# A change to a kernel

A Trainium2 kernel in raw Bass. Each change is traced through the code before it is run; then its result is given, and at the end why.

## The inputs

From the reference program:

~~~python
D_MODEL = 1024
BATCH = 1
SEQ = 512
DEPTH = 2
DEC_BATCH = 1
DEC_SEQ = 64
PAST_LEN = 512
CHUNK = 64
N_META = 16
Q_BLOCK = 128
N_EVEN = (DEPTH + 1) // 2
N_ODD = DEPTH // 2
HG_HEADS = 4
HG_DK = 128
HG_DV = 128
HG_QK = HG_HEADS * HG_DK
HG_VO = HG_HEADS * HG_DV
FOX_HEADS = 4
FOX_DH = 128
FOX_W = FOX_HEADS * FOX_DH
FOX_FORGET_INIT = 2.0
EVEN_IN = 2 * HG_QK + 2 * HG_VO + 3 * FOX_W + FOX_HEADS
EVEN_OUT = HG_VO + FOX_W
MLA_HEADS = 8
MLA_Q_LORA = 512
MLA_KV_LORA = 256
MLA_NOPE = 128
MLA_ROPE = 64
MLA_V = 128
ODD_IN = MLA_Q_LORA + MLA_KV_LORA + MLA_ROPE
ROPE_BASE = 10000.0
N_EXPERTS = 16
N_GROUPS = 4
EXPERTS_PER_GROUP = N_EXPERTS // N_GROUPS
TOP_K = 2
D_EXPERT = 256
ALPHA = (2 * DEPTH) ** 0.25
BETA = (8 * DEPTH) ** -0.25
LN_EPS = 1e-5
RMS_EPS = 1e-6
kernel_name = 'hybrid_streaming_encoder_step'
~~~

The reference program's inputs, by name, type and shape:

~~~text
x_prompt: float32 [1, 512, 1024]
x_sample: float32 [1, 64, 1024]
state_hgrn2: float32 [1, 1, 4, 128, 128]
cache_fox_k: float32 [1, 1, 512, 4, 128]
cache_fox_v: float32 [1, 1, 512, 4, 128]
cache_fox_logf: float32 [1, 1, 512, 4]
cache_mla_ckv: float32 [1, 1, 512, 256]
cache_mla_kpe: float32 [1, 1, 512, 64]
meta_tokens: float32 [16, 1024]
even_w_in: float32 [1, 1024, 3588]
hg_lb_logits: float32 [3, 512]
hg_norm_g: float32 [1, 4, 128]
fox_forget_bias: float32 [1, 4]
even_w_out: float32 [1, 1024, 1024]
mla_w_in: float32 [1, 1024, 832]
mla_q_norm_g: float32 [1, 512]
mla_kv_norm_g: float32 [1, 256]
mla_w_uq: float32 [1, 512, 1536]
mla_w_uk: float32 [1, 256, 8, 128]
mla_w_uv: float32 [1, 256, 8, 128]
mla_w_out: float32 [1, 1024, 1024]
ln_mix_g: float32 [2, 1024]
ln_mix_b: float32 [2, 1024]
ln_ffn_g: float32 [2, 1024]
ln_ffn_b: float32 [2, 1024]
router_w: float32 [1024, 16]
router_bias: float32 [16]
moe_w_gate: float32 [2, 16, 1024, 256]
moe_w_up: float32 [2, 16, 1024, 256]
moe_w_down: float32 [2, 16, 256, 1024]
~~~

## The kernel

This version passes the check below. Parts that the changes do not touch are left out, as marked.

~~~python
from contextlib import ExitStack
import numpy as np
import concourse.bass as bass
from concourse import mybir
F32 = mybir.dt.float32
BF16 = mybir.dt.bfloat16
I32 = mybir.dt.int32
ALU = mybir.AluOpType
ACT = mybir.ActivationFunctionType
AX = mybir.AxisListType.X
D = 1024
KD = D // 128
SEQ, NS, NM, PAST = 512, 64, 16, 512
TILES = [128, 128, 128, 128, NS + NM]
NT = len(TILES)
TOK = sum(TILES)
PAD = 128 * NT
META0 = SEQ + NS
HH, FH, MH = 4, 4, 8
# ... lines 20 to 42 left out
def shape_constants():
# ... lines 44 to 49 left out
    reset[:, 0:SEQ:128] = 0
    reset[:, SEQ] = 0
    reset[:, META0] = 0
    parts["reset"] = reset
    pos = np.zeros((NT, 128), np.float32)
    for i in range(4):
        pos[i] = NM + 128 * i + np.arange(128)
    pos[4, :NS] = PAST + np.arange(NS)
    pos[4, NS:NS + NM] = np.arange(NM)
# ... lines 59 to 63 left out
    valid[NS + NM:, 4] = 0
# ... lines 65 to 80 left out
    parts["m_past"] = np.broadcast_to(np.where(s < NS, 0, NEG), (128, PAST))
    same = (s < NS) == (c80 < NS)
# ... lines 83 to 93 left out
class Signal:
    def __init__(self, sem, keys, step=1):
        self.sem = sem
        self.at = {k: (n + 1) * step for n, k in enumerate(keys)}
# ... lines 98 to 102 left out
        self.eng, self.sem, self.n = eng, sem, 0
# ... lines 104 to 113 left out
def build_step(nc, const_where, consts, a, o):
    (y_prompt, y_sample, hg_prompt, fk_prompt, fv_prompt, flf_prompt, ckv_prompt, kpe_prompt,
     hg_sample, fk_sample, fv_sample, flf_sample, ckv_sample, kpe_sample) = o
    x_rows = [nc.dram_tensor(f"x_rows{s}", [TOK, D], F32).ap() for s in range(3)]
    sums = nc.dram_tensor("forget_sums", [FH, PAST + TOK], F32).ap()
    y_all = nc.dram_tensor("y_rows", [NSLOTS, D], F32).ap()
    y_rows = [y_all, y_all]
    ctx = ExitStack()
    with ctx:
        def sb(name, shape, dt=F32):
            return ctx.enter_context(nc.sbuf_tensor(name, shape, dt))
        def sem(name):
            return ctx.enter_context(nc.semaphore(name))
        def signal(name, keys, step=1):
            return Signal(sem(name), keys, step)
# ... lines 129 to 145 left out
        xr = sb("xr", [128, 2, D])
        rb = sb("rb", [128, 2, D])
        lng = sb("lng", [128, 2, D])
# ... lines 149 to 151 left out
        ARENA = 23808
        arena = sb("arena", [128, ARENA])
        cursor = [0]
        def col(n):
            c = cursor[0]
            cursor[0] += n
            assert cursor[0] <= 704
            return small[:, c:c + n]
        psum = [ctx.enter_context(nc.psum_tensor(f"pair{p}", [128, 1024], F32)) for p in range(4)]
        class Region:
            def __init__(self, start=0):
                self.n = start
            def take(self, words):
                v = arena[:, self.n:self.n + words]
                self.n += words
                assert self.n <= ARENA, self.n
                return v
        r0 = Region()
        fq = r0.take(4 * TOK).rearrange("p (h t) -> p h t", h=4)
        KCOL = NM + TOK
        fkT = r0.take(4 * KCOL).rearrange("p (h t) -> p h t", h=4)
# ... lines 173 to 175 left out
        qk = r0.take(2 * 2 * PAD).rearrange("p (b s t) -> p b s t", b=2, s=2)
        bn = r0.take(2 * 2 * PAD).rearrange("p (b s t) -> p b s t", b=2, s=2)
        qe = r0.take(2 * PAD).rearrange("p (b t) -> p b t", b=2)
        kd = r0.take(2 * PAD).rearrange("p (b t) -> p b t", b=2)
        gbuf = r0.take(2 * NL * 128).rearrange("p (b l t) -> p b l t", b=2, l=NL)
        am = lng[:, 0, :]
        junk = lng[:, 1, :]
        asb = r0.take(2 * 128).rearrange("p (b t) -> p b t", b=2)
        kdT = r0.take(2 * 128).rearrange("p (b t) -> p b t", b=2)
        og = r0.take(2 * 128).rearrange("p (b t) -> p b t", b=2)
        sp_ = r0.take(4 * 128).rearrange("p (h t) -> p h t", h=4)
        ss_ = r0.take(4 * 128).rearrange("p (h t) -> p h t", h=4)
        fks = r0.take(NT * 512).rearrange("p (b n) -> p b n", b=NT)
        lfpart = rb[:, 0, 0:TOK]
        ft = rb[:, :, :].rearrange("p b n -> p (b n)")[:, 0:3 * PAD].rearrange("p (b t) -> p b t", b=3)
        hgn = xr[:, 0, 0:512]
        consts_in = arena[:, 0:n_all - n_f32]
        r1 = Region(hg_start)
        fv = r1.take(NT * 512).rearrange("p (i n) -> p i n", i=NT)
        kpT = r1.take(4 * PAST).rearrange("p (h t) -> p h t", h=4)
        vp = r1.take(4 * 512).rearrange("p (j n) -> p j n", j=4)
        nfb = r1.take(FH * 2 * 592).rearrange("p (h s t) -> p h s t", h=FH, s=2)
        lf = r1.take(PAST + TOK)
        ff = r1.take(PAST + TOK)
        l1, l2 = xr[:, 1, 0:TOK], r1.take(TOK)
        ATT = 2 * 592 + 2 * 640
        r1.n = max(r1.n, ARENA - ATT)
        probs = [r1.take(592), r1.take(592), rb[:, 0, 0:592]]
        probs_own = rb[:, 1, 0:592]
# ... lines 205 to 211 stand in the diff
        qpT = r2.take(4 * TOK).rearrange("p (k t) -> p k t", k=4)
        qnT = r2.take(4 * TOK).rearrange("p (k t) -> p k t", k=4)
        knT = r2.take(4 * KCOL).rearrange("p (k t) -> p k t", k=4)
        mv_ = r2.take(5 * 512).rearrange("p (j n) -> p j n", j=5)
        yg_at = 5792
        assert yg_at + 2 * NT * D <= r2.n
        cvb = r2.take(2 * 256).rearrange("p (b n) -> p b n", b=2)
        cvo = cvb[:, 0, :]
        r3 = Region(r2.n)
        cqb = r2.take(2 * 512).rearrange("p (b n) -> p b n", b=2)
        kpb = r2.take(2 * 128).rearrange("p (b n) -> p b n", b=2)
        qpb = r2.take(2 * 512).rearrange("p (b n) -> p b n", b=2)
        squares = arena[:, r2.n - 2 * 512:r2.n]
        qa = r3.take(2 * 4 * NS).rearrange("p (c h t) -> p c h t", c=2, h=4)
        qm = r3.take(2 * MH * NM).rearrange("p (c h t) -> p c h t", c=2, h=MH)
        o_all = r3.take(2 * MH * TILES[4]).rearrange("p (c h t) -> p c h t", c=2, h=MH)
        assert r3.n <= r2.n
        ckpv = r2.take(4 * KVL).rearrange("p (j n) -> p j n", j=4)
        r3 = Region(r2.n)
        kpst = r2.take(4 * 128).rearrange("p (j n) -> p j n", j=4)
        qrd = r3.take(4 * 128).rearrange("p (k s) -> p k s", k=4)
        qrm = r3.take(MH * NM)
        cvp = r3.take(KVL)
        assert max(r2.n, r3.n) <= ARENA - ATT
        rtmp = arena[:, ARENA - 1024:ARENA].rearrange("p (b n) -> p b n", b=4)
        r4 = Region()
        wexp = r4.take(6 * SLOT)
        xg = r4.take(2 * D).rearrange("p (b n) -> p b n", b=2)
        xgT = r4.take(2 * D).rearrange("p (b k n) -> p b k n", b=2, k=KD)
        lpart = xg[:, 0, 0:TOK]
        yb = r4.take(2 * D).rearrange("p (b n) -> p b n", b=2)
        eg = r4.take(2 * 256).rearrange("p (b n) -> p b n", b=2)
        hb = r4.take(2 * 256).rearrange("p (b n) -> p b n", b=2)
        hT = r4.take(2 * 256).rearrange("p (b n) -> p b n", b=2)
        oneh = r4.take(2 * 5 * 64).bitcast(BF16).rearrange("p (b i t) -> p b i t", b=2, i=NT)
        yg = Region(yg_at).take(2 * NT * D).rearrange("p (i c n) -> p i c n", i=NT, c=2)
        wdiag = ring[:, 0:2 * NT * 128].rearrange("p (i c t) -> p i c t", i=NT, c=2)
        x_last = ring[:, 2 * NT * 128:2 * NT * 128 + D]
        x_far = [arena[:, lo:lo + D] for lo in (0, 3552)]
        assert 3552 + D <= yg_at
        qng = r4.take(QL + KVL)
        def residual(s, i):
            if s == 3 and i == 4:
                return x_last
            return x_far[i - 2] if s % 2 == 1 and i in (2, 3) else xr[:, i % 2, :]
        lb, omlb, tl = col(4), col(4), vecs[:, 0:12].rearrange("p (j c) -> p j c", j=3)
        mx4, se4 = col(4), col(4)
        one, neg_half = col(1), col(2)
        ebl = col(12).rearrange("p (b c) -> p b c", b=2)
        hstat = col(4)
        fb4 = vecs[:, 28:29]
        amax, nmax, rsum, rinv = col(3), col(3), col(3), col(3)
        lst = col(24).rearrange("p (b c) -> p b c", b=2)
        lmv = col(4).rearrange("p (b c) -> p b c", b=2)
        lrs = col(4).rearrange("p (b c) -> p b c", b=2)
        fmv = col(2 * NT).rearrange("p (i c) -> p i c", c=2)
        frs, fnm = col(NT), col(NT)
        FINAL = [4, 3, 0, 1, 2]
        mst = col(8).rearrange("p (b c) -> p b c", b=2)
        rbias = vecs[:, 12:28]
        rw = vecs[:, 32:32 + KD * 32].rearrange("p (k n) -> p k n", k=KD)
        w_ff = vecs[:, 32 + KD * 32:].rearrange("p (k n) -> p k n", k=KD)
        lg = col(NT * NE).rearrange("p (i e) -> p i e", i=NT)
        sc_ = col(NT * NE).rearrange("p (i e) -> p i e", i=NT)
        mk = col(NT * NE).rearrange("p (i e) -> p i e", i=NT)
        gs = col(NT * 4).rearrange("p (i e) -> p i e", i=NT)
        gs2 = col(NT * 4).rearrange("p (i e) -> p i e", i=NT)
        t5a, t5b = col(NT), col(NT)
        wts = col(2 * NT).rearrange("p (c i) -> p c i", c=2)
        posf = col(2 * NT).rearrange("p (c i) -> p c i", c=2)
        rk1 = col(NT * NE).rearrange("p (i e) -> p i e", i=NT)
        cnt, ovn, ovend = col(16), col(16), col(16)
        cur = col(4)
        assert r4.n <= ARENA - 800
        RW = arena[:, ARENA - 800:ARENA]
# ... lines 287 to 295 left out
        def ticket(key, pair=None):
# ... lines 297 to 347 left out
        def plan_out(l):
# ... lines 349 to 357 left out
            if l == 1:
                for i, pair in enumerate((0, 1, 3)):
                    ticket(("cb", l, i), pair)
# ... lines 361 to 378 left out
        for g in range(2):
            for h in range(4):
                ticket(("qn", g, h))
                ticket(("kn", g, h))
# ... lines 383 to 395 left out
            def sem(self, key):
                return self.of[pair_of[key]].sem
# ... lines 398 to 400 left out
        ps_free = Pairs("free")
        before = {}
# ... lines 403 to 409 left out
        def filled(eng, key):
            eng.wait_ge(*pe_full[key])
            return psum[pair_of[key]]
# ... lines 413 to 477 left out
        vz_sb = signal("last_value_rows_zeroed", ["fox", "mla"])
# ... lines 479 to 510 left out
        kn_sb = Written(lambda k: ("kn", *k))
# ... lines 512 to 546 left out
        for name, slot, last in (("v", 2, ("v", 4)), ("f", 0, ("f", 3)), ("q", 4, ("q", 3)),
                                 ("g", 2, ("g", 4)), ("fq", 2, ("fq", 3)), ("fk", 0, ("fk", 4)),
                                 ("fv", 4, ("fv", 4))):
# ... lines 550 to 558 left out
        item("uk", 4, 1, a["mla_w_uk"][0].rearrange("(k p) h d -> p k (h d)", p=128), ("kn", 1, 3))
        item("uv", 5, 1, a["mla_w_uv"][0].rearrange("(k p) h d -> p k (h d)", p=128), ("ex",))
# ... lines 561 to 594 left out
        def moved(ps, r, lo=0, n=512):
            a, b = ROWS[r]
            return ps[96:96 + b - a, lo + n // 4 * r:lo + n // 4 * (r + 1)]
        def att_rows(n):
            kind, _, i = att_units[n]
            if kind == "pair":
                return 4, 2 * NS, NM
            if kind == "meta":
                return 0, MH * NM, NS
            return (4 if i == 4 else i + 1), TILES[i], (0 if i == 4 else NS)
# ... lines 605 to 608 left out
        def own_keys(n):
            kind, _, i = att_units[n]
            if kind == "pair":
                return slice(NM, NM + 128), slice(0, 128)
            if kind == "meta":
                return slice(NS, 80), slice(NS, 80)
            R = TILES[4] if i == 4 else 128
            return slice(0, R), slice(0, R)
        def score_parts(n):
            kind, _, i = att_units[n]
            if kind == "pair":
                return 512 - NS, [(512 - NS, NS), (512, PAST)]
            if kind == "meta":
                return 512 - NM, [(512 - NM, NM)]
            if i == 4:
                return 432, [(432, 80), (512, PAST)]
            n = NM + 128 * (i + 1)
            return (512, [(512, n)]) if n <= 512 else (512 - n // 2, [(512 - n // 2, n // 2), (512, n // 2)])
        def row_dst(i, prompt, sample):
            if i < 4:
                return [((0, 128), prompt[NM + 128 * i:NM + 128 * i + 128, :])]
            return [((0, NS), sample[:, :]), ((NS, NS + NM), prompt[0:NM, :])]
# ... lines 631 to 637 left out
        def _(sp):
# ... lines 639 to 723 left out
            for i in FINAL:
# ... lines 725 to 727 left out
                sp.dma_start(dst, rows if i < 4 else rows[0:NS, :]).then_inc(y_st[0].sem, 16)
# ... lines 729 to 731 left out
        def _(pool):
# ... lines 733 to 769 left out
            pool.memset(fv[64:128, 4, :], 0.0).then_inc(vz_sb.sem, 1)
            pool.dma_start(vp, a["cache_fox_v"][0, 0].rearrange("(j p) h d -> p j (h d)", p=128)).then_inc(past_in.sem, 16)
            pool.dma_start(kpT, a["cache_fox_k"]).then_inc(past_in.sem, 16)
            pool.dma_start(lf[0:4, 0:PAST], a["cache_fox_logf"]).then_inc(past_in.sem, 16)
# ... lines 774 to 793 left out
            pool.dma_start(fp[:, NM:NM + SEQ], lf[0:4, PAST:PAST + SEQ], allow_slow_non_contiguous=True).then_inc(lf_st.sem, 16)
            pool.dma_start(fp[:, 0:NM], lf[0:4, PAST + META0:PAST + TOK], allow_slow_non_contiguous=True).then_inc(lf_st.sem, 16)
            pool.dma_start(flf_sample[0, 0].rearrange("t h -> h t"), lf[0:4, PAST + SEQ:PAST + META0],
                           allow_slow_non_contiguous=True).then_inc(lf_st.sem, 16)
            def load_residual(s, i):
# ... lines 799 to 811 left out
                elif s == 0:
                    pool.dma_start(dst[0:NS], xf[1][:, :]).then_inc(sm, 16)
                    pool.dma_start(dst[NS:NS + NM], xf[2][:, :]).then_inc(sm, 16)
# ... lines 815 to 881 left out
                for x in (NX - 2, NX - 1):
                    pool.wait_ge(*y_st[x % 2][(l, x)])
                for i in (range(3) if l == 0 else (4, 0, 3, 1)):
                    gather_rows(l, i)
            pool.wait_ge(*zero_st["all"])
            pool.wait_ge(*g_sb[4])
            layer_norm_rows(0)
            experts(0)
            pool.dma_start(qng[:, 0:QL], a["mla_q_norm_g"][0].partition_broadcast(128)).then_inc(mg_in.sem, 16)
            pool.dma_start(qng[:, QL:QL + KVL], a["mla_kv_norm_g"][0].partition_broadcast(128)).then_inc(mg_in.sem, 16)
            layer_norm_row(1, 0)
            load_residual(1, 4)
            scale_row(1, 1)
            for i in range(NT):
                if i + 1 < NT:
                    store_row(1, i + 1)
                if i + 2 < NT:
                    scale_row(1, i + 2)
                P, b = TILES[i], i % 2
                if i == 3:
                    pool.dma_start(ckpv, a["cache_mla_ckv"][0, 0].rearrange("(j p) n -> p j n", p=128)).then_inc(past_in.sem, 16)
                    for c in range(2):
                        pool.dma_start(kpst[:, :, 64 * c:64 * c + 64],
                                       a["cache_mla_kpe"][0, 0].rearrange("(j p) n -> p j n", p=128)).then_inc(past_in.sem, 16)
                pool.wait_ge(*mi_ms[i])
                inverse_root(mst[0:P, b, 2:4], mst[0:P, b, 0:2], RMS_EPS, mi_a)
                pool.wait_ge(*mi_sb[i])
                store_rows(i, cvb[:, i % 2, :], ckv_prompt[0, 0], ckv_sample[0, 0], mi_st[i % 2].sem)
                store_rows(i, kpb[:, i % 2, 0:ROPE], kpe_prompt[0, 0], kpe_sample[0, 0], mi_st[i % 2].sem)
# ... lines 911 to 917 stand in the diff
                P = TILES[i]
                pool.wait_ge(*(r_mv[(3, i)] if i >= 3 else mi_ms[("final", i)]))
                inverse_root(frs[0:P, i:i + 1], fmv[0:P, i, 1:2], LN_EPS / ALPHA ** 2, r_rs)
            final_scale(4)
            gather_rows(1, 2)
            for i in FINAL[1:]:
                final_scale(i)
        @block.tensor
        def _(pe):
            def transpose_tile(s, i, src):
                P = TILES[i]
                ps = claim(pe, ("T", s, i))
                for k in range(KD):
                    last = pe.transpose(ps[:, 128 * k:128 * k + P], src[0:P, 128 * k:128 * k + 128], ident[0:P, 0:P])
                last.then_inc(pe_full.sem(("T", s, i)), 1)
            def last_tile(ps, w, tokens, lo=0):
                K, n = w.shape[1], w.shape[2]
                m = 3 * n // 4
                for k in range(K):
                    for a, b in ROWS:
                        pe.matmul(ps[a:b, lo:lo + m], tokens(k)[:, a:b], w[:, k, 0:m],
                                  start=(k == 0), stop=(k == K - 1))
                    for t in range(3 * k, 3 * k + 3):
                        r, c = divmod(t, K)
                        a, b = ROWS[r]
                        last = pe.matmul(moved(ps, r, lo, n), tokens(c)[:, a:b], w[:, c, m:n],
                                         start=(c == 0), stop=(c == K - 1))
                return last
            def to_tokens(key, i, w, n, chunks=KD, src=None, sl=None):
# ... lines 947 to 955 left out
            def to_features(key, w, src, ncol):
                ps = claim(pe, key)
                chunks = src.shape[1]
                n = ncol if ncol <= 512 else ncol // 2
                for s in range(ncol // n):
                    for k in range(chunks):
                        last = pe.matmul(ps[0:w.shape[2], 512 * s:512 * s + n], w[:, k, :], src[:, k, n * s:n * s + n],
                                         start=(k == 0), stop=(k == chunks - 1))
                last.then_inc(pe_full.sem(key), 1)
# ... lines 965 to 974 left out
            for nm in ("v", "g"):
                if nm == "g":
                    pe.wait_ge(*q0_in["all"])
                    to_features(("q", 0), head0["q"], xT, TOK)
# ... lines 979 to 981 left out
            def unit_a(u):
# ... lines 983 to 988 left out
                for n in range(1, NL + 1):
                    for lo, hi in ((0, 64), (64, 128)):
                        if n < NL:
                            keys = queries = gbuf[:, u % 2, n, lo:hi]
                        else:
                            keys, queries = (qk[:, h % 2, v, c0 + lo:c0 + hi] for v in range(2))
                        last = pe.matmul(ps[lo:hi, 64 * (n - 1):64 * n], keys, queries, start=True, stop=True)
                last.then_inc(pe_full.sem(("A", u)), 1)
            def unit_b(u):
# ... lines 998 to 1008 left out
                if i == 4:
                    pe.wait_ge(*state_in["all"])
                    pe.matmul(oo[NS:P, :], asb[NS:P, u % 2, NS:P], hv[NS:P, i, hc], start=True, stop=True)
                    pe.matmul(oo[0:NS, :], asb[0:NS, u % 2, 0:NS], hv[0:NS, i, hc], start=True, stop=False)
                    last = pe.matmul(oo[0:NS, :], qe[:, h % 2, SEQ:META0], ss_[:, h, :], start=False, stop=True)
# ... lines 1014 to 1018 left out
                if i == 4:
                    pe.matmul(s_bank[:, 0:128], kdT[NS:NS + NM, u % 2, :], hv[NS:NS + NM, 4, hc], start=True, stop=True)
                    last = pe.matmul(s_bank[:, 128:256], kdT[0:NS, u % 2, :], hv[0:NS, 4, hc], start=True, stop=True)
# ... lines 1022 to 1084 left out
                if i < NT:
                    fk_step(i)
                j = i - 1
                P = TILES[j]
                pe.wait_ge(*fk_sb[j])
                ps = claim(pe, ("fkt", j))
                for h in range(4):
                    last = pe.transpose(ps[:, 128 * h:128 * h + P], fks[0:P, j, 128 * h:128 * h + 128], ident[0:P, 0:P])
                last.then_inc(pe_full.sem(("fkt", j)), 1)
            w = weights(pe, "fv")
            for i in range(NT):
                to_tokens(("fv", i), i, w, 512)
            pe.wait_ge(*past_in["fox"])
            def att_scores(n):
                kind, h, i = att_units[n]
                nb, P, k0 = att_rows(n)
                W, c0 = 128 * nb, 128 * i
                if kind == "pair":
                    pe.wait_ge(*qa_sb[h // 2])
                elif kind == "meta":
                    pe.wait_ge(*qa_sb[1])
                ps = claim(pe, ("S", n))
                start, parts = score_parts(n)
                hh = h % 4
                if kind == "fox":
                    lq, keys, past = [fq[:, h, c0:c0 + P]], [fkT[:, h, :]], [kpT[:, h, :]]
                    m_diag = const("m_causal")
                elif kind == "mla":
                    lq = [qnT[:, hh, c0:c0 + P], qpT[:, h // 2, c0:c0 + P]]
# ... lines 1114 to 1124 stand in the diff
                    if i < 4:
                        ks = [k_[:, done:done + cols] for k_ in keys]
                        mask = m_diag if done + cols == NM + W else None
                    elif kind == "fox":
                        ks, mask = (past, const("m_past")) if done else ([k_[:, NM + 512:NM + TOK] for k_ in keys],
                                                                         const("m_own_fox"))
                    else:
                        ks = past if done else own
                    for c, (q_, k_) in enumerate(zip(lq, ks)):
                        last = pe.matmul(ps[0:P, lo:lo + cols], q_, k_, start=(c == 0),
                                         stop=(mask is None and c == len(lq) - 1))
                    done += cols
                    if mask is not None:
                        m = mask.shape[1]
                        last = pe.matmul(ps[0:P, lo + cols - m:lo + cols], identb[0:P, 0:P], mask[0:P, :],
                                         start=False, stop=True)
                last.then_inc(pe_full.sem(("S", n)), 1)
            def att_transpose(n):
                nb, P, k0 = att_rows(n)
                pe.wait_ge(*sc_sb[n])
                ps = claim(pe, ("PT", n))
                src, eye, (cols, rows) = probs_of(n), ident[0:P, 0:P], own_keys(n)
                if att_units[n][0] == "meta":
                    cols = rows = slice(0, 80)
                last = pe.transpose(ps[rows, 0:P], src[0:P, cols], eye)
                for j in range(nb):
                    last = pe.transpose(ps[:, 512 + 128 * j:512 + 128 * j + P],
                                        src[0:P, 80 + 128 * j:208 + 128 * j], eye)
                last.then_inc(pe_full.sem(("PT", n)), 1)
            def att_values(n):
# ... lines 1155 to 1164 left out
                elif kind == "mla":
                    hc = slice(128 * (h % 4), 128 * (h % 4) + 128)
                    values = [(mv_[rows, 4, hc], [mv_[:, j, hc] for j in range(nb)])]
                else:
                    outs.append(psum[pair_of[("PT", n)]][:, 384:512])
                    own = cvp if kind == "pair" else cvo
                    values = [(own[rows, 128 * c:128 * c + 128], [ckpv[:, j, 128 * c:128 * c + 128] for j in range(nb)])
# ... lines 1172 to 1192 left out
            def out_and_experts(l):
# ... lines 1194 to 1197 left out
                for i in range(NT):
# ... lines 1199 to 1202 left out
                    for half, w in ((0, w0), (1, w1)):
                        if i == NT - 1:
                            last = last_tile(ps, w, lambda k: mixed(k, i), 512 * half)
                            continue
# ... lines 1207 to 1249 left out
            def residual_rows(i):
                ps = claim(pe, ("cb", 1, i))
# ... lines 1252 to 1254 left out
            def expert_rows(i):
                ps = psum[pair_of[("cb", 1, i)]]
# ... lines 1257 to 1260 left out
                last.then_inc(pe_full.sem(("cb", 1, i)), 1)
# ... lines 1262 to 1396 left out
                ps = claim(pe, ("pt", j))
                for k in range(3):
                    rows = ckpv[:, j, 128 * k:128 * k + 128] if k < 2 else kpst[:, j, :]
                    last = pe.transpose(ps[:, 128 * k:128 * k + 128], rows, ident)
                last.then_inc(pe_full.sem(("pt", j)), 1)
            pe.wait_ge(*state_in["q_rope"])
            def rope_t(i):
                P = TILES[i]
                pe.wait_ge(*qp_sb[i])
                ps = claim(pe, ("qt", i))
                for k in range(4):
                    last = pe.transpose(ps[:, 128 * k:128 * k + P], qpb[0:P, i % 2, 128 * k:128 * k + 128], ident[0:P, 0:P])
                last.then_inc(pe_full.sem(("qt", i)), 1)
            for i in range(NT):
                P = TILES[i]
                if i == NT - 1:
                    latents_t(i)
                    rope_t(i - 1)
                pe.wait_ge(*mt_sb[i])
                ps = claim(pe, ("qp", i))
                for k in range(4):
                    last = pe.matmul(ps[0:P, 0:512], cqT[:, k, 128 * i:128 * i + P], uqr[:, k, :],
                                     start=(k == 0), stop=(k == 3))
                last.then_inc(pe_full.sem(("qp", i)), 1)
                if 1 <= i < NT - 1:
                    rope_t(i - 1)
            uq, uk, uv, ukT = (weights(pe, nm) for nm in ("uq", "uk", "uv", "ukT"))
            pe.wait_ge(*pt_sb[3])
            for g in range(2):
# ... lines 1426 to 1440 stand in the diff
                for h in range(4):
                    for c in range(2):
                        last = pe.matmul(ps[:, 512 * c + 80 * h:512 * c + 80 * h + 80],
                                         ukT[:, 4 * g + h, 128 * c:128 * c + 128], qnT[:, h, SEQ:TOK], start=True, stop=True)
                last.then_inc(pe_full.sem(("qa", g)), 1)
                pe.wait_ge(*qt_sb[4])
                pe.wait_ge(*mvs_sb[(g, 4)])
                pe.wait_ge(*kn_sb[(g, 3)])
                attention(MLA_AT[g], MLA_AT[g + 1])
            for n in absorbed:
                pe.wait_ge(*ps_free[("PT", n)])
            ps = claim(pe, ("ex",))
            for h in range(MH):
                for c in range(2):
                    lo = 512 * (h // 4) + 80 * (h % 4)
                    last = pe.matmul(ps[:, lo:lo + 80], uv[:, c, 128 * h:128 * h + 128], o_all[:, c, h, :],
                                     start=(c == 0), stop=(c == 1))
            last.then_inc(pe_full.sem(("ex",)), 1)
            out_and_experts(1)
            pe.wait_ge(*wd_sb[1])
            for i in range(3):
                residual_rows(i)
                expert_rows(i)
        @block.scalar
        def _(act):
            chain = Chain(act, c_act)
            copy = act.copy
            act.dma_start(head0["f"], w_in_d["f0"]).then_inc(f0_in.sem, 16)
            act.dma_start(vecs[:, :], a["vectors"]).then_inc(vec_in.sem, 16)
            def evac_tile(s, i):
                P, key = TILES[i], ("T", s, i)
                ps = filled(act, key)
# ... lines 1473 to 1482 left out
            def q_copy(h):
# ... lines 1484 to 1486 left out
                copy(token_halves(qk[:, h % 2, 1, 0:TOK]), token_halves(filled(act, ("q", h)))).then_inc(ps_free.sem(("q", h)), 1)
            def f_exp(h):
                if h >= 1:
                    act.wait_ge(*b_sb[h - 1])
                act.activation(token_halves(ft[:, 0, 0:TOK]), token_halves(filled(act, ("f", h))), ACT.Exp, scale=-1.0).then_inc(ps_free.sem(("f", h)), 1)
# ... lines 1492 to 1494 left out
            def b_steps(h):
# ... lines 1496 to 1502 left out
                for i, (lo, hi) in enumerate([(128 * i, 128 * i + 128) for i in range(4)]
                                             + [(SEQ, META0), (META0, TOK)]):
# ... lines 1505 to 1528 left out
            def copy_scaled(dst, key, n, scale):
                ps = filled(act, key)
                src = ps[:, 0:n] if n <= 512 else token_halves(ps)
                act.mul(dst if n <= 512 else token_halves(dst), src, scale).then_inc(ps_free.sem(key), 1)
            def fk_copy(i):
                P, key = TILES[i], ("fk", i)
                token_rows(copy, fks[0:P, i, :], filled(act, key), i).then_inc(ps_free.sem(key), 1)
            f_exp(0)
            for i in range(NT):
                P = TILES[i]
                token_rows(copy, hv[0:P, i, :], filled(act, ("v", i)), i).then_inc(ps_free.sem(("v", i)), 1)
# ... lines 1540 to 1544 left out
            for i in range(NT):
                P, key = TILES[i], ("g", i)
                token_rows(lambda out, ps: act.activation(out, ps, ACT.Exp, scale=-1.0), hgate[0:P, i, :],
                           filled(act, key), i).then_inc(ps_free.sem(key), 1)
            for u in range(20):
# ... lines 1550 to 1552 left out
                if u == 18:
                    copy(token_halves(lfpart), token_halves(filled(act, ("lfp", 0)))).then_inc(ps_free.sem(("lfp", 0)), 1)
                if u in BETWEEN and BETWEEN[u][0] == "fq" and KD - 1 in BETWEEN[u][2]:
                    n = BETWEEN[u][1]
                    copy_scaled(fq[:, n, :], ("fq", n), TOK, SC_FOX)
# ... lines 1558 to 1576 left out
            for i in range(1, NT + 1):
# ... lines 1578 to 1581 left out
                ps = filled(act, key)[:, 0:512].rearrange("p (h t) -> p h t", h=4)
                if j == 4:
                    copy(fkT[:, :, 0:NM], ps[:, :, NS:P])
                copy(fkT[:, :, NM + 128 * j:NM + 128 * j + P], ps[:, :, 0:P]).then_inc(ps_free.sem(key), 1)
            for i in range(NT):
                P, key = TILES[i], ("fv", i)
                if i == 4:
                    act.wait_ge(*vz_sb["fox"])
                token_rows(copy, fv[0:P, i, :], filled(act, key), i).then_inc(ps_free.sem(key), 1)
            def att_exp(n):
# ... lines 1592 to 1603 left out
                else:
# ... lines 1605 to 1607 left out
                    filled(act, ("S", n))
                    act.activation(dst, src, ACT.Exp, bias=nmax[0:P, b:b + 1],
                                              accum_out=rsum[0:P, b:b + 1]).then_inc(ps_free.sem(("S", n)), 1)
            def att_pt(n):
# ... lines 1612 to 1614 left out
                ps = filled(act, ("PT", n))
# ... lines 1616 to 1626 left out
            def out_and_experts(l):
                for i in range(NT):
                    evac_tile(2 * l, i)
                    if i >= 3:
                        lo, hi = ((0, 512), (512, TOK))[i - 3]
                        key = ("lp", l, i - 3)
                        copy(lpart[:, lo:hi], filled(act, key)[:, 0:hi - lo]).then_inc(ps_free.sem(key), 1)
# ... lines 1634 to 1641 left out
                for e in range(NX + 1):
                    if e < NX:
                        act.wait_ge(*gu_ps[(l, e)])
                        if e >= 2:
                            act.wait_ge(*h_sb[(l, e - 2)])
                        lo = 512 * (e % 2)
                        act.activation(eg[:, e % 2, :], psum[1][:, lo:lo + 256], ACT.Exp, scale=-1.0).then_inc(eg_sb.sem, 1)
                    if e + 1 < NX:
                        rows_copy(e + 1)
                    if e == NX and l == 1:
                        for i in range(3):
                            for c in range(2):
                                last = act.mul(wdiag[:, i, c, :], ident, wts[:, c, i:i + 1])
                        last.then_inc(wd_sb.sem, 1)
                    if e >= 1:
                        act.wait_ge(*dn_ps[(l, e - 1)])
                        if e >= 3:
                            act.wait_ge(*y_st[(e - 1) % 2][(l, e - 3)])
                        copy(yb[:, (e - 1) % 2, 0:512], psum[2][:, 0:512]).then_inc(y_sa.sem, 1)
                m = ov[l]
                act.wait_ge(*ix_sb[(l, LAST_IX)])
                count = act.value_load(ovi[0:1, 0:1], min_val=0, max_val=NOV)
                with act.Fori(0, NOV) as b:
                    with act.If(count > b):
                        act.wait_ge(m["gu"], b + 1)
                        act.activation(eg[:, 0, :], psum[1][:, 0:256], ACT.Exp, scale=-1.0).then_inc(m["ex"], 1)
            out_and_experts(0)
            def latents_copy(j):
                P = TILES[j]
# ... lines 1671 to 1677 stand in the diff
                    half = slice(64 * v, 64 * v + 64)
                    if j == 4:
                        copy(peT[half, v, 0:NM], ps[half, 768 + NS:768 + P])
                    last = copy(peT[half, v, NM + 128 * j:NM + 128 * j + P], ps[half, 768:768 + P])
                if j == 4:
                    last = copy(ped[:, PAST:], ps[:, 768:768 + P])
                last.then_inc(ps_free.sem(("mt", j)), 1)
            evac_tile(1, 0)
            for i in range(NT):
                if i + 1 < NT:
                    evac_tile(1, i + 1)
                if i < NT:
                    P, b = TILES[i], i % 2
                    ps = filled(act, ("mi", i))
                    if i >= 2:
                        act.wait_ge(*mi_sb[i - 2])
                    if i >= 1:
                        act.wait_ge(*mi_ms[i - 1])
                    act.activation(squares[0:P, 0:QL], ps[0:P, 0:QL], ACT.Square, scale=QL ** -0.5, accum_out=mst[0:P, b, 0:1])
                    act.activation(squares[0:P, QL:QL + KVL], ps[0:P, QL:QL + KVL], ACT.Square, scale=KVL ** -0.5,
                                   accum_out=mst[0:P, b, 1:2]).then_inc(mi_ms.sem, 1)
                if 1 <= i < NT:
                    latents_copy(i - 1)
            for j in range(4):
                ps = filled(act, ("pt", j))
                cs = slice(128 * j, 128 * j + 128)
                copy(ckpT[:, :, cs], ps[:, 0:256].rearrange("p (k t) -> p k t", k=2))
                copy(ped[:, cs], ps[:, 256:384]).then_inc(ps_free.sem(("pt", j)), 1)
            def rope_copy(j):
                P, key = TILES[j], ("qt", j)
                ps = filled(act, key)[:, 0:512].rearrange("p (k t) -> p k t", k=4)
                if j < 4:
                    act.mul(qpT[:, :, 128 * j:128 * j + P], ps, SC_MLA).then_inc(ps_free.sem(key), 1)
                    return
                act.wait_ge(*pez_sb["queries"])
                for v in range(2):
                    half = slice(64 * v, 64 * v + 64)
                    act.mul(qrd[half, :, half], ps[half, :, 0:NS], SC_MLA)
                    last = act.mul(qrm[half, :].rearrange("p (k v t) -> p k v t", k=4, v=2)[:, :, v, :],
                                   ps[half, :, NS:P], SC_MLA)
                last.then_inc(ps_free.sem(key), 1)
            for j in range(NT):
                if j == NT - 1:
                    latents_copy(j)
                if j >= 1:
                    rope_copy(j - 1)
            for g in range(2):
                if g == 1:
                    for n in (MLA_AT[1] - 2, MLA_AT[1] - 1):
# ... lines 1727 to 1741 stand in the diff
            copy(xT[:, 4:8, SEQ:TOK], ps[:, 1, :, :]).then_inc(ps_free.sem(("ex",)), 1)
            out_and_experts(1)
            for i in range(3):
                ps, scratch = filled(act, ("cb", 1, i))[:, :], arena[:, D + D * (i % 2):2 * D + D * (i % 2)]
                if i == 2:
                    act.wait_ge(*mi_ms[("final", 0)])
                chain(act.activation(scratch, ps, ACT.Identity, scale=1.0 / D, accum_out=fmv[:, i, 0:1]))
                chain(act.mul(fnm[:, i:i + 1], fmv[:, i, 0:1], -(D ** -0.5)))
                act.activation(scratch, ps, ACT.Square, scale=D ** -0.5, bias=fnm[:, i:i + 1],
                               accum_out=fmv[:, i, 1:2]).then_inc(mi_ms.sem, 1)
        @block.vector
        def _(dve):
            chain = Chain(dve, c_dve)
            tt, ts, stt, copy = dve.tensor_tensor, dve.tensor_scalar, dve.scalar_tensor_tensor, dve.tensor_copy
            def bc(v, n):
                return v.unsqueeze(len(v.shape)).to_broadcast(list(v.shape) + [n])
            dve.memset(one, 1.0)
            dve.memset(lg, 0.0)
            dve.memset(ft[:, 2, TOK:PAD], 0.0)
            dve.memset(asb[64:128, :, 0:64], 0.0)
            chain(dve.memset(qk[:, :, :, TOK:PAD], 0.0))
            dve.wait_ge(vec_in.sem, vec_in.total)
            chain(dve.tensor_reduce(mx4, tl.rearrange("p j c -> p c j"), AX, ALU.max))
            tt(tl, tl, mx4.unsqueeze(1).to_broadcast([128, 3, 4]), ALU.subtract).then_inc(lb_done.sem, 1)
            dve.wait_ge(*lb_e["exp"])
            chain(dve.tensor_reduce(se4, tl.rearrange("p j c -> p c j"), AX, ALU.add))
            chain(dve.reciprocal(se4, se4))
            chain(tt(lb, tl[:, 0, :], se4, ALU.mult))
            chain(ts(omlb, lb, -1.0, 1.0, ALU.mult, ALU.add))
            def gate(i):
                P, key = TILES[i], ("g", i)
                dve.wait_ge(*ps_free[key])
                chain(ts(hgate[0:P, i, :], hgate[0:P, i, :], 1.0, None, ALU.add))
                chain(dve.reciprocal(hgate[0:P, i, :], hgate[0:P, i, :]))
                tt(hgate[0:P, i, :], hgate[0:P, i, :], hgn[0:P, :], ALU.mult).then_inc(g_sb.sem, 1)
# ... lines 1777 to 1806 left out
            def unit_a(u):
# ... lines 1808 to 1810 left out
                ps = filled(dve, key)
# ... lines 1812 to 1853 left out
            for u in range(20):
# ... lines 1855 to 1862 left out
                if u == 19:
                    dve.wait_ge(*zero_st["all"])
                    ps = filled(dve, ("lf", 0))
# ... lines 1866 to 1877 left out
            chain(stt(lf[0:4, PAST:PAST + TOK], l1[0:4, :], 0.0, l2[0:4, :], ALU.min, ALU.subtract))
            own, ones = PAST, const("ones")
            scan_of = lambda lo, hi, init: dve.tensor_tensor_scan(
                ff[0:4, lo:hi], ones[0:4, 0:1].to_broadcast([4, hi - lo]), lf[0:4, lo:hi], init, ALU.mult, ALU.subtract)
            scan_of(0, PAST, 0.0)
            chain(scan_of(own + META0, own + TOK, 0.0))
            scan_of(own, own + SEQ, ff[0:4, own + TOK - 1:own + TOK])
            scan_of(own + SEQ, own + META0, ff[0:4, PAST - 1:PAST]).then_inc(lf_sb.sem, 1)
            def att_max(n):
# ... lines 1887 to 1891 left out
                src = filled(dve, key)[0:P, start:start + W - k0]
# ... lines 1893 to 1909 left out
            def att_own(n):
                _, P, k0 = att_rows(n)
                ps = filled(dve, ("PT", n))
# ... lines 1913 to 1916 left out
            def att_out(n):
# ... lines 1918 to 1921 left out
                if kind in ("pair", "meta"):
                    dst = o_all[:, :, 2 * h:2 * h + 2, 0:NS] if kind == "pair" else o_all[:, :, :, NS:]
# ... lines 1924 to 1945 left out
            def layer_norm_tile(s, i):
# ... lines 1947 to 1955 left out
                ps = filled(dve, key)
# ... lines 1957 to 1980 left out
            def router(l):
# ... lines 1982 to 2015 left out
                ps = filled(dve, key)
# ... lines 2017 to 2058 left out
            def slot_tokens(l, g):
                slotf, group = f80(R[9])[:, 0:NE], IX_GROUPS[g]
                key, es = ("ix", l, g), slice(group[0], group[-1] + 1)
                ps = filled(dve, key)[:, 512:512 + 2 * NE].rearrange("p (e c) -> p e c", c=2)
# ... lines 2063 to 2066 left out
            def experts(l):
# ... lines 2068 to 2108 left out
                with dve.Fori(0, NOV) as b:
                    with dve.If(count > b):
# ... lines 2111 to 2143 left out
                        assert steps[0] == STEPS
# ... lines 2145 to 2151 left out
            def logits_copy(l, g):
                key = ("lg", l, g)
                P, lo, hi = ((128, 0, 4), (TILES[4], 4, 5))[g]
                src = filled(dve, key)[0:P, 512:512 + NT * NE].rearrange("p (i e) -> p i e", i=NT)
# ... lines 2156 to 2159 left out
            def latents(i):
                P, b, key = TILES[i], i % 2, ("mi", i)
                ps = filled(dve, key)
# ... lines 2163 to 2212 left out
            dve.memset(peT[64:128, 0, :], 0.0)
            dve.memset(peT[0:64, 1, :], 0.0).then_inc(pez_sb.sem, 1)
# ... lines 2215 to 2231 left out
            for i in range(NT):
                P, b, key = TILES[i], i % 2, ("qp", i)
                ps = filled(dve, key)[0:P, 0:512].rearrange("p (h s d) -> p h s d", h=MH, s=2)
                v = lambda n: rt(P, n).rearrange("p (h d) -> p h d", h=MH)
                cs, sn = (t[0:P, i, :].unsqueeze(1).to_broadcast([P, MH, 32]) for t in (cos, sin))
# ... lines 2237 to 2240 left out
                tt(v(0), ps[:, :, 0, :], cs, ALU.mult)
                tt(v(1), ps[:, :, 1, :], sn, ALU.mult)
                tt(v(2), ps[:, :, 0, :], sn, ALU.mult)
                tt(v(3), ps[:, :, 1, :], cs, ALU.mult).then_inc(ps_free.sem(key), 1)
# ... lines 2245 to 2252 left out
            dve.memset(cvp[NS:128, :], 0.0)
            copy(cvp[0:NS, :], cvo[0:NS, :])
            pad_probs()
            for g in range(2):
# ... lines 2257 to 2261 left out
                ps = filled(dve, key)[:, :].rearrange("p (c n) -> p c n", c=2)[:, :, 0:320].rearrange("p c (h t) -> p c h t", h=4)
                copy(qa, ps[:, :, :, 0:NS])
                copy(qm[:, :, 4 * g:4 * g + 4, :], ps[:, :, :, NS:]).then_inc(ps_free.sem(key), 1)
# ... lines 2265 to 2296 left out
            for i in range(3):
                ps = filled(dve, ("cb", 1, i))[:, :]
                final_norm(i, ps, mi_ms[("final", i)], ("cb", 1, i))
# ... lines 2300 to 2303 left out
_L = NM + SEQ
_OUTS = [(1, SEQ, D), (1, NS, D), (1, 1, HH, DH, DH), (1, 1, _L, FH, DH), (1, 1, _L, FH, DH), (1, 1, _L, FH),
         (1, 1, _L, KVL), (1, 1, _L, ROPE), (1, 1, HH, DH, DH), (1, 1, NS, FH, DH), (1, 1, NS, FH, DH),
         (1, 1, NS, FH), (1, 1, NS, KVL), (1, 1, NS, ROPE)]
def kernel(**inputs):
# ... lines 2309 to 2324 left out
    tokens = np.concatenate([np.asarray(inputs[n]).reshape(-1, D) for n in ("x_prompt", "x_sample", "meta_tokens")])
# ... lines 2326 to 2347 left out
~~~

## The check

Each version is built for the chip and then run in the instruction-level simulator with its race detector on. The run must end, and the outputs must be finite and agree with the reference within bounds. A version can fail by a data race, a semaphore race, a deadlock, NaN or inf, wrong values, a read of memory that it has not written, or a refusal by the build. The simulator fills memory that was never written with NaN and refuses most reads of bytes that still belong to an earlier tile.

## Change 1, to the kernel above

~~~diff
--- before.py
+++ after.py
@@ -205,7 +205,7 @@
         pT = r1.take(2 * 640).rearrange("p (b t) -> p b t", b=2)
         r2 = Region()
         cqT = r2.take(4 * TOK).rearrange("p (k t) -> p k t", k=4)
-        ckT = r2.take(2 * TOK).rearrange("p (k t) -> p k t", k=2)
+        ckT = r2.take(2 * KCOL).rearrange("p (k t) -> p k t", k=2)
         ckpT = r2.take(2 * PAST).rearrange("p (k t) -> p k t", k=2)
         peT = r2.take(2 * KCOL).rearrange("p (v t) -> p v t", v=2)
         ped = r2.take(PAST + TILES[4])
@@ -911,7 +911,7 @@
             for b in range(2):
                 pool.wait_ge(mi_st[b].sem, mi_st[b].total)
             pool.wait_ge(*pe_full[("qt", 4)])
-            pool.memset(mv_[64:128, 4, :], 0.0).then_inc(vz_sb.sem, 1)
+            pool.memset(mv_[:, 4, :], 0.0).then_inc(vz_sb.sem, 1)
             layer_norm_rows(2)
             experts(1)
             def final_scale(i):
@@ -1114,11 +1114,11 @@
                     keys, m_diag = [knT[:, hh, :], peT[:, h % 2, :]], const("m_group")
                 elif kind == "pair":
                     lq = [qa[:, c, 2 * (h % 2):2 * (h % 2) + 2, :] for c in range(2)] + [qrd[:, h, :]]
-                    own = [ckT[:, 0, SEQ:META0], ckT[:, 1, SEQ:META0], ped[:, PAST:PAST + NS]]
+                    own = [ckT[:, 0, NM + SEQ:NM + META0], ckT[:, 1, NM + SEQ:NM + META0], ped[:, PAST:PAST + NS]]
                     past = [ckpT[:, 0, :], ckpT[:, 1, :], ped[:, 0:PAST]]
                 else:
                     lq = [qm[:, 0, :, :], qm[:, 1, :, :], qrm]
-                    own = [ckT[:, 0, META0:TOK], ckT[:, 1, META0:TOK], ped[:, PAST + NS:]]
+                    own = [ckT[:, 0, 0:NM], ckT[:, 1, 0:NM], ped[:, PAST + NS:]]
                 done = 0
                 for lo, cols in parts:
                     mask = None
@@ -1426,15 +1426,20 @@
                 for h in range(4):
                     hd = 4 * g + h
                     to_features(("qn", g, h), uq[:, :, 128 * hd:128 * hd + 128], cqT, TOK)
-                    to_features(("kn", g, h), uk[:, :, 128 * hd:128 * hd + 128], ckT, TOK)
+                    to_features(("kn", g, h), uk[:, :, 128 * hd:128 * hd + 128], ckT[:, :, 0:NM + SEQ], NM + SEQ)
                     if (g, h) == (0, 0):
                         rope_t(NT - 1)
                 for j in range(NT):
                     ps = claim(pe, ("mv", g, j))
-                    P = TILES[j]
                     for k in range(2):
-                        last = pe.matmul(ps[0:P, 0:512], ckT[:, k, 128 * j:128 * j + P], uv[:, k, 512 * g:512 * g + 512],
-                                         start=(k == 0), stop=(k == 1))
+                        if j == NT - 1:
+                            for q in range(4):
+                                last = pe.matmul(ps[32 * q:32 * q + NM, 0:128], ckT[:, k, 0:NM],
+                                                 uv[:, k, 512 * g + 128 * q:512 * g + 128 * q + 128],
+                                                 start=(k == 0), stop=(k == 1))
+                            continue
+                        last = pe.matmul(ps[:, 0:512], ckT[:, k, NM + 128 * j:NM + 128 * j + 128],
+                                         uv[:, k, 512 * g:512 * g + 512], start=(k == 0), stop=(k == 1))
                     last.then_inc(pe_full.sem(("mv", g, j)), 1)
                 pe.wait_ge(*qn_sb[(g, 3)])
                 ps = claim(pe, ("qa", g))
@@ -1671,7 +1676,10 @@
                 ps = filled(act, ("mt", j))
                 cs = slice(128 * j, 128 * j + P)
                 copy(cqT[:, :, cs], ps[:, 0:512].rearrange("p (k t) -> p k t", k=4)[:, :, 0:P])
-                copy(ckT[:, :, cs], ps[:, 512:768].rearrange("p (k t) -> p k t", k=2)[:, :, 0:P])
+                latent = ps[:, 512:768].rearrange("p (k t) -> p k t", k=2)
+                copy(ckT[:, :, NM + 128 * j:NM + 128 * j + P], latent[:, :, 0:P])
+                if j == 4:
+                    copy(ckT[:, :, 0:NM], latent[:, :, NS:P])
                 if j == 0:
                     act.wait_ge(*pez_sb["all"])
                 for v in range(2):
@@ -1727,15 +1735,21 @@
                         act.wait_ge(*oT_ps[n])
                 for h in range(4):
                     copy_scaled(qnT[:, h, :], ("qn", g, h), TOK, SC_MLA)
-                    copy(knT[:, h, 0:NM], filled(act, ("kn", g, h))[:, 512 + META0 - TOK // 2:512 + TOK // 2])
-                    copy_scaled(knT[:, h, NM:KCOL], ("kn", g, h), TOK, 1.0)
+                    key = ("kn", g, h)
+                    keys = filled(act, key)[:, :].rearrange("p (s t) -> p s t", s=2)[:, :, 0:(NM + SEQ) // 2]
+                    copy(knT[:, h, 0:NM + SEQ].rearrange("p (s t) -> p s t", s=2), keys).then_inc(ps_free.sem(key), 1)
                     if (g, h) == (0, 0):
                         rope_copy(NT - 1)
                 for j in range(NT):
                     P, key = TILES[j], ("mv", g, j)
                     if j == 4:
                         act.wait_ge(*vz_sb["mla"])
-                    copy(mv_[0:P, j, :], filled(act, key)[0:P, 0:512]).then_inc(ps_free.sem(key), 1)
+                        ps = filled(act, key)
+                        for q in range(4):
+                            last = copy(mv_[NS:NS + NM, 4, 128 * q:128 * q + 128], ps[32 * q:32 * q + NM, 0:128])
+                        last.then_inc(ps_free.sem(key), 1)
+                        continue
+                    copy(mv_[:, j, :], filled(act, key)[:, 0:512]).then_inc(ps_free.sem(key), 1)
                 attention(MLA_AT[g], MLA_AT[g + 1])
             ps = filled(act, ("ex",))[:, :].rearrange("p (s n) -> p s n", s=2)[:, :, 0:320].rearrange("p s (h t) -> p s h t", h=4)
             copy(mixT[:, 0:4, SEQ:TOK], ps[:, 0, :, :])
~~~

### Trace

1. The diff, in order.
 - `ckT` grows from 2×TOK to 2×KCOL words, which moves every later `r2` buffer.
 - The pool memset of `mv_[..., 4, :]` covers all 128 partitions.
 - The pair and meta units take their own keys from shifted `ckT` columns.
 - `("kn", g, h)` has 528 columns instead of 592. `("mv", g, j)` reads shifted columns, and j=4 becomes four 16-row matmuls in four quadrants.
 - `latents_copy` writes `ckT` at offset NM, plus the meta columns at 0.
 - The `knT` copy becomes one copy; the `mv_` copy for j=4 becomes four.

2. Sizes: TOK = 592, KCOL = 608. In words:
 - `cqT` 0..2368, `ckT` 2368..3584 (formerly to 3552), `ckpT` to 4608, `peT` to 5824, `ped` to 6416.
 - `qpT` to 8784, `qnT` to 11152, `knT` to 13584, `mv_` to 16144, `cvb` to 16656.
 - `cqb` 17680, `kpb` 17936, `qpb` 18960.
 - `r3`: `qa` 17168, `qm` 17424, `o_all` 18704, which is at most 18960.
 - `ckpv` 19984 (KVL = 256), `kpst` 20496; `qrd` 20496, `qrm` 20624, `cvp` 20880.
 - The bound is ARENA − ATT = 23808 − 2464 = 21344, so 20880 fits by 464 words (1856 bytes).
 - `yg_at + 2 * NT * D` = 16032 is at most 16144. The build asserts hold.

3. Do the fixed addresses still match the moved buffers? `x_far` is at 0 and 3552, and `yg_at = 5792`. Formerly 3552 was exactly the end of `ckT`, and 5792 exactly the end of `peT`. Now `ckT` covers 3552..3583, inside `x_far[1]`, and `peT` covers 5792..5823, inside `yg[:, 0, 0, 0:32]`. No assert compares these ends with `peT`. Both overlaps need a lifetime check.

4. `ckT` against `x_far[1]`, residual (1, 3). Words 3552..3583 are `ckT[:, 1, 576:608]`. `latents_copy(j)` writes columns 16+128j onward: j=0 gives 16..143, j=3 gives 400..527, and j=4 gives 528..607. Only j=4 reaches the overlap. It runs after `evac_tile(1, 3)` and `evac_tile(1, 4)`, whose transposed tiles need the norm that consumed the residual. Its meta copy writes only columns 0..15. For s=3 the region already overlapped `ckpT`, and pair scores read `ckT` and `ckpT` in the same unit. That suspicion closes as far as the printed lines show.

5. `peT` against `yg` tile 0. Words 5792..5823 are `peT[:, 1, 576:608]`. The ACT writes there come from `latents_copy(4)`, late enough. But DVE also writes `dve.memset(peT[0:64, 1, :], 0.0).then_inc(pez_sb.sem, 1)`, covering all 608 columns of partitions 0..63. That now includes the first 32 words of the first gathered expert row of tile 0.

6. Who else touches those words then? Pool in layer 0 runs `for i in (range(3) if l == 0 ...)`: `gather_rows(l, i)`, filling `yg` for i=0 by DMA before `layer_norm_row(1, 0)`. Normalising (1, 0) consumes it. Is the memset ordered behind that use? ACT needs `pez_sb["all"]` only at `latents_copy(0)`, in trip i=1, so this wait does not place the memset after the norm. The memsets stand right after the definitions and calls ending at line 2212, and before lines 2215 to 2231, where the layer-1 norm and `latents` loop would most naturally stand. Those lines are left out, so the exact order is not visible. The old layout kept `peT` at 4576..5792, clear of both `x_far[1]` and `yg`, which is what an early memset would require.

7. If the memset precedes the norm, the pool gather DMA and the DVE memset write the same bytes. The pool waits printed before the gather are on `y_st`, a completion of row stores, and none names `pez_sb`. Nothing printed orders the memset and the gather. Had the memset waited for the gather, it would zero 32 values in 64 rows instead.

8. `kn` key: `ncol` = 528 gives n = 264, in PSUM columns 0..263 and 512..775, each within one bank. ACT reads `(s t)` with t 0..263 into `knT[:, h, 0:528]`. The order is meta then prompt, as before. The largest mla read, i=3, is 16+512 = 528 columns, so nothing unwritten is read. `ps_free` is incremented once per key, as before.

9. `mv` j=4: for q = 0..3 the outputs are `ps[0:16]`, `[32:48]`, `[64:80]`, `[96:112]`, 128 columns each. k is outermost, so four groups are open in one bank. The Trainium skill's PSUM page says `first_mm` clears bits per bank and 32-partition quadrant, so groups in different quadrants are independent. K = 128 rows give a single row tile with four column tiles, which may share the bank. ACT reads exactly the written rows and lands them on partitions 64..79. The increment is on the last copy.

10. `mv_[:, 4, :]` memset: rows 0..63 are now zero instead of sample values. The mla units use rows 0..127; only rows 64..79 carry meta values, and zeros elsewhere are finite. ACT waits `vz_sb["mla"]` before its copies. Pool waits `pe_full[("qt", 4)]`, issued by PE after `(g, h) == (0, 0)`, before any `mv`; no cycle arises. Its words 15632..16143 lie partly in `yg` tile 4, consumed before the tile-4 latents existed.

11. Own keys: pair reads columns 528..591, samples; meta reads 0..15. Both come from `latents_copy(4)`, whose increment of `("mt", 4)` follows the two `ckT` copies on ACT's in-order queue, and PE waits `mt_sb[4]` in the `qp` loop. Right data, ordered.

12. Weighing: the new matmuls, copies and counts close. What remains is the 32-word overlap of `peT` with `yg` tile 0, left by the constant 5792. If the zeroing memset stands before the norm of tile (1, 0), as its place and the old tight layout suggest, the gather DMA and the DVE memset should meet unordered, and a data race is expected first. A memset ordered after that norm, by a wait or an explicit drain, would leave the version clean. The forecast leans to the race, with real doubt because the deciding lines are left out.

Verdict before the run: it fails with a data race (chance of passing: 42 in 100).

### Result

The version failed with a data race.

~~~text
RaceCondition: Single-core race (core 0)
WRITE(arena) without proper synchronization with prior op WRITE(arena) that updates token_rows_gathered0 to 16, but this WRITE only waited on token_rows_gathered0 >= 0. The prior op is SDMA packets on SWDGE queue 0 (qPoolDynamic) engines 0,1,2,3,4,5,6,7,8,9,10,11,12,13,14,15 (#69 on engine 0).
Prior Instruction I-935 :  PL DMACopy out=[dt.float32@arena_set+5792:[[23808, 128], [1, 1024]]] in=[dt.float32@y_rows_set:[[1024, 3200], [1, 1024]], dt.int32@ints_set:[[64, 128], [1, 1]], R[Pool_last_index_933]] queue=qPoolDynamic mode=Copy oob_is_err=True cce_op=AluOpType.bypass single_packet=False ant_dge_precooked=False  update:S[token_rows_gathered0]+=16
Current Instruction I-9537 : DVE Memset out=[dt.float32@arena_set+5216:[[23808, 64], [1, 608]]] mode=Const constant=0  update:S[rope_keys_then_paired_queries_padded]++1
~~~

## Trying a fix

Steps 5 and 7 found this: I-935 gathers into `yg` at 5792; I-9537 clears `peT[0:64, 1, :]`, 5216..5823, on DVE without waiting for `token_rows_gathered0`. `yg_at` must move with `peT`'s end. The same stale constant, 3552 in `x_far` and its assert, should follow `ckT`'s end.

~~~diff
--- before.py
+++ after.py
@@ -214,5 +214,5 @@
         knT = r2.take(4 * KCOL).rearrange("p (k t) -> p k t", k=4)
         mv_ = r2.take(5 * 512).rearrange("p (j n) -> p j n", j=5)
-        yg_at = 5792
+        yg_at = 5824
         assert yg_at + 2 * NT * D <= r2.n
         cvb = r2.take(2 * 256).rearrange("p (b n) -> p b n", b=2)
@@ -248,6 +248,6 @@
         wdiag = ring[:, 0:2 * NT * 128].rearrange("p (i c t) -> p i c t", i=NT, c=2)
         x_last = ring[:, 2 * NT * 128:2 * NT * 128 + D]
-        x_far = [arena[:, lo:lo + D] for lo in (0, 3552)]
-        assert 3552 + D <= yg_at
+        x_far = [arena[:, lo:lo + D] for lo in (0, 3584)]
+        assert 3584 + D <= yg_at
         qng = r4.take(QL + KVL)
         def residual(s, i):
~~~

Both constants move by the same 32 words as the buffers behind `ckT`, so `x_far[1]` ends at 4608, where `peT` starts, and `yg` starts at 5824, where `peT` ends. `yg` ends at 16064, below 16144, so its assert holds. The `r4` buffers do not move; new neighbours there, or a fault in the new `mv` matmuls hidden by this race, remain the risk. A pass is likely. Chance of passing: 82 in 100.

The patched version passed the check.

The run confirms that the moved constants end the reported race; the patched version was not run on a chip. It is a cure: the old spacing of `yg` and `x_far[1]` to the buffers behind `ckT` is restored with no added wait, and the change keeps all its parts. The `x_far` hunk was not tested alone, so its need is unproven. Both offsets are still literals: an assert of `yg_at` against the end of `peT` would guard `yg_at`, but not the 3584 of `x_far`. Moving `yg_at` is one cure and not the only one: the bytes could stay shared if the memset were ordered after the last read of the gathered rows.

## Why change 1 failed

A DMA's write and an engine's write to shared bytes need an order, or the bytes must not be shared; the rule comes from the message and the code. Before the change `peT` ended exactly where `yg` began, so the memset needed no wait for the gather.

A chip could be harmed: if the memset lands after the gather and before the rows are read, 32 values in 64 rows become zero. The other order looks harmless, since the mla key reads stop at column 527. Not run on a chip.

The trace in hindsight. The forecast was right. Steps 3 and 5 decided it, and step 7 named the pair of writes.

Steps 6 and 7 rested on left-out lines for the place of the memset against the layer-1 norm, and partly on a guess from the old tight layout. The message settles that the memset does not wait for the gather. The `ckT` overlap with `x_far[1]` in step 4 was not reported by the run, and the patched version removes it, so no run shows whether it was harmless. The matmul, copy and key-column changes of steps 8 to 11 stay in the patched version.

To carry over. When a buffer in a sequentially carved region grows, recompute its end and that of every later buffer against the fixed offsets of views that alias the region. For each new overlap, look for a wait or a chain of waits that puts each write after the last use of the bytes it replaces, early zeroing memsets included.
